# A change to a kernel

A Trainium2 kernel in Tile. Each change is traced through the code before it is run; then its result is given, and at the end why.

## The inputs

From the reference program:

~~~python
D_MODEL = 1024
BATCH = 1
SEQ = 128
DEPTH = 1
DEC_BATCH = 1
DEC_SEQ = 1024
PAST_LEN = 128
GRID_W = 64
MLA_HEADS = 8
Q_RANK = 384
KV_RANK = 256
NOPE_DIM = 64
ROPE_DIM = 32
MLA_V_DIM = 64
ROPE_BASE = 10000.0
Q_BLOCK = 128
MLA_SCALE = (NOPE_DIM + ROPE_DIM) ** -0.5
MLSTM_HEADS = 4
MLSTM_DK = 128
MLSTM_DV = 256
MLSTM_CHUNK = 64
FFN_HIDDEN = ((8 * D_MODEL // 3 + 255) // 256) * 256
EPS = 1e-6
IN_SIZES = (Q_RANK, KV_RANK, ROPE_DIM,
            MLSTM_HEADS * MLSTM_DK, MLSTM_HEADS * MLSTM_DK, MLSTM_HEADS * MLSTM_DV,
            4 * MLSTM_HEADS, MLSTM_HEADS * MLSTM_DV, 2 * D_MODEL)
N_IN = Q_RANK + KV_RANK + ROPE_DIM + 2 * MLSTM_HEADS * MLSTM_DK + 2 * MLSTM_HEADS * MLSTM_DV + 4 * MLSTM_HEADS + 2 * D_MODEL
kernel_name = "hybrid_mla_mlstm_diffusion_step"
~~~

The reference program's inputs, by name, type and shape:

~~~text
x_prompt: float32 [1, 128, 1024]
x_sample: float32 [1, 1024, 1024]
cache_ckv: float32 [1, 1, 128, 256]
cache_krope: float32 [1, 1, 128, 32]
state_C: float32 [1, 1, 2, 4, 256, 128]
state_n: float32 [1, 1, 2, 4, 128]
state_m: float32 [1, 1, 2, 4]
c: float32 [1, 1024]
c_ctx: float32 [1024]
w_mod: float32 [1, 1024, 6144]
b_mod: float32 [1, 6144]
g_norm_mix: float32 [1, 1024]
w_in: float32 [1, 1024, 5808]
b_gates: float32 [1, 16]
g_q_norm: float32 [1, 384]
w_uq: float32 [1, 384, 768]
g_kv_norm: float32 [1, 256]
w_ukv: float32 [1, 256, 1024]
g_mlstm_norm: float32 [1, 1024]
w_o_mla: float32 [1, 512, 1024]
w_o_mlstm: float32 [1, 1024, 1024]
w_out: float32 [1, 1024, 1024]
g_norm_ffn: float32 [1, 1024]
w_ffn_in: float32 [1, 1024, 5632]
w_ffn_out: float32 [1, 2816, 1024]
g_final: float32 [1024]
~~~

## The kernel

This version passes the check below. Parts that the changes do not touch are left out, as marked.

~~~python
import contextlib
import numpy as np
import concourse.bass as bass
import concourse.tile as tile
from concourse import mybir
from concourse.masks import make_identity
F32 = mybir.dt.float32
R32 = mybir.dt.float32r
I32 = mybir.dt.int32
AF = mybir.ActivationFunctionType
ALU = mybir.AluOpType
AX = mybir.AxisListType
# ... lines 13 to 19 left out
T = TP + TS
NCH = T // P
CW = 384
# ... lines 23 to 27 left out
HA = 8
# ... lines 29 to 46 left out
class K:
# ... lines 48 to 51 left out
    def nm(self, s):
        self.n += 1
        return f"{s}_{self.n}"
    def hi(self, out, in_, scale=None):
        if scale is None:
# ... lines 57 to 62 left out
    PB = {("ps1", "mm"): 6, ("ps1", "mx"): 2,
          ("ps2", "mm"): 2, ("ps2", "p1"): 4, ("ps2", "p3"): 2, ("ps3", "mx"): 3, ("ps3", "st"): 2, ("ps3", "pv"): 2, ("ps3", "mm"): 1, ("ps4", "mm"): 6, ("ps4", "m6"): 2}
    def bank(self, pool, tag):
        return pool.tile([P, 512], F32, name=self.nm(tag), tag=tag, bufs=self.PB[(pool.name, tag)])
    def load_w(self, src, kt, w, bufs=None):
        nc = self.nc
        n = kt * w
        raw = self.wp.tile([P, n], F32, name=self.nm("wr"), tag="wr", bufs=self.wb[0])
        nc.sync.dma_start(raw, src)
        h = self.wp.tile([P, n], R32, name=self.nm("wh"), tag="wo", bufs=self.wb[1])
        l = self.wp.tile([P, n], R32, name=self.nm("wl"), tag="wo", bufs=self.wb[1])
        self.hi(h, raw)
        self.lo(l, raw, h)
        return (h.rearrange("p (k f) -> p k f", k=kt), l.rearrange("p (k f) -> p k f", k=kt))
    def mm3(self, out, lhs, rhs, first, last):
        mm = self.nc.tensor.matmul
        mm(out, lhs[0], rhs[0], start=first, stop=False)
        mm(out, lhs[0], rhs[1], start=False, stop=False)
        self.pe = mm(out, lhs[1], rhs[0], start=False, stop=last).ins
    def gemm_tile(self, w, x, evac, pool, tag, chunks=CHUNKS, m=P, f0=0):
        kt = len(x)
        for ci, (c0, cw) in enumerate(chunks):
            ps = self.bank(pool, tag)
# ... lines 86 to 101 left out
    def rsqrt(self, ssq, width, n, pool):
# ... lines 103 to 108 left out
        for _ in range(3):
# ... lines 110 to 113 left out
    def row_rstd(self, rbc, acc, n, pool, pp, tag, chunks=CHUNKS):
        nc = self.nc
        for c0, cw in chunks:
            nt = -(-cw // P)
            at = [min(i * P, cw - P) for i in range(nt)]
            st = self.bank(pp, tag)
            for i in range(nt):
                nc.tensor.matmul(st[:, i:i + 1], acc[:, c0 + at[i]:c0 + at[i] + P], self.ones[:, 0:1],
                                 start=True, stop=True)
            r = pool.tile([P, nt], F32, name=self.nm("r"), tag="rs_o")
            self.rstd(r, st[:, :nt], nt, n, pool)
# ... lines 125 to 127 left out
            bc = self.bank(pp, tag)
# ... lines 129 to 140 left out
    def modulate(self, raw, t, sc, sh, k):
        nc = self.nc
        nc.vector.tensor_scalar(raw[:, :TP], t[:, :TP], sc[:, k, 0:1], sh[:, k, 0:1], op0=ALU.mult, op1=ALU.add)
        nc.vector.tensor_scalar(raw[:, TP:], t[:, TP:], sc[:, k, 1:2], sh[:, k, 1:2], op0=ALU.mult, op1=ALU.add)
# ... lines 145 to 171 left out
    def dram(self):
# ... lines 173 to 181 left out
        self.d_qn = t([HA * NOPE, T], F32, name="d_qn")
        self.d_qr = t([HA * ROPE, T], F32, name="d_qr")
        self.d_ko = t([HA * NOPE, NK], F32, name="d_ko")
        self.d_vo = t([HA, P, NCH + 1, AV], F32, name="d_vo")
# ... lines 186 to 191 left out
    def wstream(self, specs, ahead=2, prime=False):
        raws = []
        def load(i):
            src, kt, w = specs[i]
            raw = self.wp.tile([P, kt * w], F32, name=self.nm("wr"), tag="wr", bufs=self.wb[0])
            self.nc.sync.dma_start(raw, src)
            raws.append(raw)
# ... lines 199 to 202 left out
        for i, (_, kt, w) in enumerate(specs):
# ... lines 204 to 210 left out
    def tick(self, n=1):
        while n and self.q:
            try:
                next(self.q[0])
# ... lines 215 to 224 left out
    def rows(self, rbc, acc, n, pool, pp, tag):
# ... lines 226 to 229 left out
        st = self.bank(pp, tag)
        for i in range(nt):
            nc.tensor.matmul(st[:, i:i + 1], acc[:, at[i]:at[i] + P], self.ones[:, 0:1], start=True, stop=True)
        r = pool.tile([P, nt], F32, name=self.nm("r"), tag="rs_o")
        self.rstd(r, st[:, :nt], nt, n, pool)
        yield
        for b in range(0, nt, 2):
# ... lines 237 to 241 left out
            bc = self.bank(pp, tag)
# ... lines 243 to 251 left out
    def inputs(self):
        es = contextlib.ExitStack
        rb, ps, mm = es(), es(), es()
        self.q = []
        self.stores = []
        self.arB = rb.enter_context(self.pool("arB", side="right"))
# ... lines 258 to 263 left out
        pp = self.pp = ps.enter_context(self.tc.tile_pool(name="ps1", bufs=1, space=PSUM, reuse_waits="tile"))
# ... lines 265 to 268 left out
        self.sp = mm.enter_context(self.pool("u"))
        self.mp = mm.enter_context(self.pool("m"))
# ... lines 271 to 288 left out
        self.z2(mm)
    def start(self, vp):
        nc, a, pp = self.nc, self.a, self.pp
# ... lines 292 to 308 left out
        def gemv(b, q, w):
            if q == 0:
                gb[b] = self.bank(pp, "mx")[0:2]
            for k in range(2):
                nc.tensor.matmul(gb[b], self.silc[:, 2 * q + k, :], w[:, k], start=q + k == 0, stop=q + k == 4)
        def params(b):
# ... lines 315 to 317 left out
            pm = self.bank(pp, "mx")[:, 0:8].rearrange("p (f j) -> p f j", j=2)
# ... lines 319 to 335 left out
        for _ in self.rows(rbc, acc, D, sp, pp, "mm"):
            pass
# ... lines 338 to 341 left out
        loadv = lambda h, j: wv.__setitem__((h, j), next(vws))
# ... lines 343 to 379 left out
        def vmm(h, c, k):
            if k == 0:
                ps[c] = self.bank(pp, "mm")
# ... lines 383 to 408 left out
        for h in range(HM):
            for grp in (GA, GB):
                for k in range(KD):
                    if h == 0 and grp is GA and k < 4:
# ... lines 413 to 415 left out
                    if grp is GB and k in (3, 7) and h + 1 < HM:
                        loadv(h + 1, k // 4)
                    if h and grp is GA:
# ... lines 419 to 452 left out
    def z_lat(self, x):
# ... lines 454 to 456 left out
        def lat_pair(names, ws, sq, acc):
            def dst(g):
# ... lines 459 to 461 left out
                return [R[nm][:, col(j, g)] for nm, _ in names for j in range(2)]
            def done(g):
                for nm, _ in names:
# ... lines 465 to 479 left out
    def norm(self, zs, acc, off, row):
        nc = self.nc
        yield from self.rows(acc, acc, len(zs) * P, self.sp, self.pp, "mx")
# ... lines 483 to 489 left out
    def z_qk(self, h, x):
        nc, a, pp = self.nc, self.a, self.pp
# ... lines 492 to 497 left out
        def rest():
            q, k = t
            nc.sync.dma_start(self.d_q[:, :, h, :].rearrange("c p t -> p c t"), q.rearrange("p (c t) -> p c t", c=NCH))
            for n, (c0, cw) in enumerate(CHUNKS):
                m = cw // P
                sb = self.bank(pp, "mx")
                tb = self.bank(pp, "mx")
# ... lines 505 to 509 left out
                st = self.M(4 if (h + n) % 2 else 2, [P, 2, CW], "sst")
                for j, src in enumerate((sb, tb)):
                    nc.scalar.activation(st[:, j], src[:, :cw], AF.Copy, scale=KSCALE)
                    nc.sync.dma_start(self.d_s[c0 // P:c0 // P + m, :, j, h * P:(h + 1) * P].rearrange("c p t -> p c t"),
                                      st[:, j].rearrange("p (c t) -> p c t", c=m))
# ... lines 515 to 586 left out
    def gates(self):
        nc, a, o, pp = self.nc, self.a, self.o, self.pp
        V, S = nc.vector, nc.scalar
        M = self.M(4, [P, T], "g")
# ... lines 591 to 595 left out
        I, F, A, U, L, Z, N, E = (g() for _ in range(8))
# ... lines 597 to 622 left out
        for r, st, _ in dirs:
            V.tensor_tensor_scan(A[r][:, ::st], self.ones[r], F[r][:, ::st], 0.0, op0=ALU.mult, op1=ALU.add)
        yield
        V.scalar_tensor_tensor(I, I, bi, A, op0=ALU.add, op1=ALU.subtract)
        for r, st, _ in dirs:
            V.tensor_tensor_scan(F[r][:, ::st], Z[r], I[r][:, ::st], NEG, op0=ALU.add, op1=ALU.max)
        nc.gpsimd.memset(GB, 0.0)
        for r, _, e in dirs:
# ... lines 631 to 636 left out
        ps = self.bank(pp, "mx")
# ... lines 638 to 648 left out
        ps = self.bank(pp, "mx")
# ... lines 650 to 661 left out
        for r, _, e in dirs:
# ... lines 663 to 668 left out
        tp = self.bank(pp, "mx")
# ... lines 670 to 672 left out
        db = self.bank(pp, "mx")
        nc.tensor.matmul(db[:, 0:NR], self.ones[0:NR], Z[:, 0:NR], start=True, stop=True)
        S.copy(self.dec, db[:, 0:NR])
    def lat_kv(self):
        self.ckv = []
        raw = []
        for f, (sh, sl) in enumerate(((3, 5), (2, 4))):
            h, l = self.M(sh, [P, T], "lh", R32), self.M(sl, [P, T], "ll", R32)
            self.ckv.append((h, l))
            for c0, cw in CHUNKS:
                raw.append((f, slice(c0, c0 + cw)))
        ld = []
        for n in range(len(raw) + 2):
            if n < len(raw):
                w = self.bp.tile([P, CW], F32, name=self.nm("wl"), tag="sr" if n % 2 else "mj")
                self.nc.sync.dma_start(w, self.d_lat[raw[n][0]][:, raw[n][1]])
                ld.append(w)
            if n >= 2:
                (h, l), c, w = self.ckv[raw[n - 2][0]], raw[n - 2][1], ld[n - 2]
# ... lines 692 to 694 left out
    def stage(self):
        if self.half is None:
            self.sn = 1 - self.sn
            self.half = self.M(self.sn, [P, 2, GT], "st")
# ... lines 699 to 702 left out
    def proj(self):
# ... lines 704 to 709 left out
        w = next(ws)
        cc, cch, ccl = (self.sp.tile([P, 2, P], dt, name=n, tag="u2", bufs=self.ub)
                        for n, dt in (("cc", F32), ("cch", R32), ("ccl", R32)))
        nc.sync.dma_start(cc, a["c_ckv"])
        self.hi(cch, cc)
        self.lo(ccl, cc, cch)
        cckv = [(cch[:, k], ccl[:, k]) for k in range(2)]
        ckv = self.ckv
        for p in range(4):
            t = None
            def put(ps, c0, cw):
                nc.scalar.copy(t[:, c0 % GT:c0 % GT + cw], ps[:, :cw])
            for i, ch in enumerate(self.HC):
                if i % 2 == 0:
                    t = self.stage()
                self.gemm_tile(w, ckv, put, *self.fps, chunks=[ch])
                if i % 2:
                    self.store(self.d_ko[p * P:(p + 1) * P, ch[0] - HT:ch[0] + HT], t)
                if i == 1:
                    wn = next(ws)
                yield
            t = self.sp.tile([P, TP], F32, name=self.nm("kc"), tag="u2", bufs=self.ub)
            self.gemm_tile(w, cckv, put, *self.fps, chunks=[(0, P)])
            self.store(self.d_ko[p * P:(p + 1) * P, T:], t)
            w = wn
            yield
        for g in range(2):
            for i in range(NCH + 1):
                x, c = (ckv, i * P) if i < NCH else (cckv, 0)
                ps = self.bank(*self.fps)
                for k in range(2):
                    self.mm3(ps[:, :256], (x[k][0][:, c:c + P], x[k][1][:, c:c + P]), (w[0][:, k, :], w[1][:, k, :]),
                             k == 0, k == 1)
                if i % 2 == 0:
                    v = self.stage()[:, 0:4 * P].rearrange("p (h c v) -> p h c v", h=4, c=2)
                nc.scalar.copy(v[:, :, i % 2], ps[:, :256].rearrange("p (h v) -> p h v", h=4))
                if i % 2:
                    self.store(self.d_vo[4 * g:4 * g + 4, :, i - 1:i + 1, :].rearrange("h p c v -> p h c v"), v)
                if i == 4:
                    wn = next(ws)
                yield
            w = wn
        for b in range(2):
            zq = []
            for f in range(3):
                t = self.M(2 + f, [P, 2, GT], "zq", R32)
                zq.append((t[:, 0], t[:, 1]))
                for j in range(2):
                    zr = self.sp.tile([P, HT], F32, name=self.nm("zr"), tag="u2", bufs=self.ub)
                    nc.sync.dma_start(zr, self.d_lat[2 + f][:, b * GT + j * HT:b * GT + (j + 1) * HT])
                    c = slice(j * HT, (j + 1) * HT)
                    self.hi(t[:, 0, c], zr)
                    self.lo(t[:, 1, c], zr, t[:, 0, c])
            cs = self.M(5, [P, 2, GT], "cs")
            nc.sync.dma_start(cs, a["ropeq"][:, :, b * GT:(b + 1) * GT])
            def evac(ps, c0, cw):
                nc.scalar.activation(t[:, c0:c0 + cw], ps[:, :cw], AF.Copy, scale=SCALE)
            for p in range(4):
                t = self.stage()
                for i, ch in enumerate(self.HC[:2]):
                    self.gemm_tile(w, zq, evac, *self.fps, chunks=[ch])
                    if i == 0:
                        wn = next(ws)
                    yield
                self.store(self.d_qn[p * P:(p + 1) * P, b * GT:(b + 1) * GT], t)
                w = wn
            for p in range(2):
                t = self.stage()
                for i, (c0, cw) in enumerate(self.HC[:2]):
                    r = [self.sp.tile([P, HT], F32, name=self.nm("rp"), tag="u2", bufs=self.ub) for _ in range(2)]
                    for e in range(2):
                        self.gemm_tile(w, zq, lambda ps, c0, cw: nc.vector.tensor_mul(r[e], ps[:, :cw], cs[:, e, c0:c0 + cw]),
                                       *self.fps, chunks=[(c0, cw)], f0=e * P)
                        if e == 0 and i == 0:
                            wn = next(ws, None)
                        yield
                    nc.gpsimd.tensor_tensor(t[:, c0:c0 + cw], r[0], r[1], op=ALU.add)
                self.store(self.d_qr[p * P:(p + 1) * P, b * GT:(b + 1) * GT], t)
                w = wn
    def fill(self, n=1):
        with self.tc.issue_after(self.pe):
# ... lines 791 to 798 stand in the diff
        with self.pool("ml", side="right") as mp, self.tc.tile_pool(name="ps2", bufs=1, space=PSUM, reuse_waits="tile") as pp:
            self.fps = (pp, "mm")
            self.neg = mp.tile([P, 2, P], F32, name="neg")
            nc.sync.dma_start(self.neg, a["neg"])
            steps = [(d, 0, False, d == 1) for d in range(2)]
            for t in range(8):
                steps.append((0, 1 + t, True, t >= 4))
                steps.append((1, 8 - t, True, t >= 4))
            n = len(steps)
            ld, fr, po = {}, {}, {}
            self.hb, self.Vt = {}, {}
            C = None
            for i in range(-3, n + 1):
                def load(i=i):
                    if i + 3 < n:
                        ld[i + 3] = self.mload(i + 3, *steps[i + 3], mp)
                    self.flush(2)
                if i < 0:
                    load()
                if i == -2:
                    self.fill(self.FILL[0])
                if i == n - self.END:
                    self.fill(99)
                    self.flush()
# ... lines 823 to 830 stand in the diff
                if 0 <= i + 1 < n:
                    work, fr[i + 1] = self.mfront(*steps[i + 1], *ld.pop(i + 1))
                    side.append(work)
                if i - 1 >= 0 and po[i - 1]:
                    side.append(self.mpost(steps[i - 1][1], *po.pop(i - 1), mp, pp))
                if i == -1:
                    C = mp.tile([P, 8, VW], F32, name="C")
                    nc.sync.dma_start(C, a["st_C"])
                if 0 <= i < n:
                    po[i] = self.mback(*steps[i], *fr.pop(i), C, mp, pp, side, load)
                for w in side:
                    for _ in w:
                        pass
            self.flush()
    def mload(self, i, d, c, carried, second, mp):
        nc = self.nc
        eng = nc.gpsimd if i < 1 else nc.sync
        N = mp.tile([P, HM, P], F32, name=self.nm("N"), tag="N", bufs=4)
        eng.dma_start(N, self.d_nm[0, d, :, c].partition_broadcast(P))
        S = mp.tile([P, 2, HM * P], F32, name=self.nm("S"), tag="S", bufs=4)
        eng.dma_start(S, self.d_s[c])
        Q = W = None
        if c not in self.Vt:
            V = self.Vt[c] = mp.tile([P, HM, VW], F32, name=f"V{c}")
            nc.gpsimd.memset(V[:, :, DV:VW], 1.0)
            eng.dma_start(V[:, :, 0:DV], self.d_v[c])
        if carried:
            Q = mp.tile([P, HM, P], F32, name=self.nm("Q"), tag="Q", bufs=4)
            eng.dma_start(Q, self.d_q[c])
            W = self.wp.tile([P, HM, P], F32, name=self.nm("W"), tag="ws", bufs=3)
            eng.dma_start(W, self.d_nm[1, d, :, c].partition_broadcast(P))
        return S, N, Q, W
    def mfront(self, d, c, carried, second, S, E, Q, W):
        nc = self.nc
        G = nc.gpsimd
        r = 64 * d + c
        h4 = lambda t: t.rearrange("p (h t) -> p h t", h=HM)
        last = c == (NCH - 1 if d == 0 else 1)
        K = None if last else h4(S[:, 1])
        def work():
            G.tensor_tensor(E, E, self.neg[:, d:d + 1, :].broadcast_to([P, HM, P]), op=ALU.add)
            if carried:
                G.tensor_tensor(Q, Q, W, op=ALU.mult)
            yield
            for h in range(HM):
                nc.scalar.activation(E[:, h], E[:, h], AF.Exp, bias=self.tok[:, 2, r + 9 * h:r + 9 * h + 1])
            if not last:
                G.tensor_tensor(K, K, self.tok[:, 1, r:r + 28:9].unsqueeze(2).broadcast_to([P, HM, P]), op=ALU.mult)
            yield
            nc.vector.tensor_mul(E, E, h4(S[:, 0]))
        return work(), (E, Q, K)
    def mback(self, d, c, carried, second, A, Q, K, C, mp, pp, side, load):
        nc = self.nc
        r0 = 64 * d + c
        if second:
            out = self.hb[c]
        else:
            out = self.hb[c] = mp.tile([P, HM, DV], F32, name=self.nm("h"), tag="h", bufs=8)
        V = self.Vt[c]
        ssq = mp.tile([P, HM], F32, name=self.nm("ssq"), tag="ssq", bufs=2)
        den = mp.tile([P, HM, 1], F32, name=self.nm("den"), tag="den", bufs=2)
        Co = None if carried else mp.tile([P, HM, VW], F32, name=self.nm("Co"), tag="Co", bufs=2)
        mm = nc.tensor.matmul
        for h in range(HM):
            r = 4 * d + h
            if h % 2 == 0:
                pd = pp.tile([P, 2, 512], F32, name=self.nm("p1"), tag="p1", bufs=2)
            p1 = pd[:, h % 2, :VW]
            self.pe = mm(p1, A[:, h], V[:, h], start=True, stop=not carried).ins
            if carried:
                mm(p1, Q[:, h], C[:, r], start=False, stop=True)
            if K is not None:
                p3 = self.bank(pp, "p3")[:, :VW]
                self.pe = mm(p3, K[:, h], V[:, h], start=True, stop=True).ins
                if carried:
                    nc.vector.scalar_tensor_tensor(C[:, r], C[:, r], self.dec[:, r0 + 9 * h:r0 + 9 * h + 1], p3,
                                                   op0=ALU.mult, op1=ALU.add)
                else:
                    nc.scalar.copy(Co[:, h], p3)
            self.fill(self.FILL[1 + h])
            if h == 0:
                load()
            for w in side:
                next(w, None)
            if h % 2 == 1:
                dn, dh = pd[:, :, DV], den[:, h - 1:h + 1, 0]
                nc.vector.scalar_tensor_tensor(dh, dn, -1.0, self.tok[:, 0, r0 + 9 * h - 9:r0 + 9 * h + 1:9], op0=ALU.mult, op1=ALU.max)
                nc.vector.tensor_tensor(dh, dn, dh, op=ALU.max)
                nc.vector.reciprocal(dh, dh)
                for i in (h - 1, h):
                    if second:
                        nc.vector.scalar_tensor_tensor(out[:, i], pd[:, i % 2, 0:DV], den[:, i], out[:, i], op0=ALU.mult, op1=ALU.add)
                    else:
                        nc.scalar.activation(out[:, i], pd[:, i % 2, 0:DV], AF.Copy, scale=den[:, i])
        if not carried:
            self.store(self.o["C"][d], Co)
        return (out, ssq) if second else None
    def mpost(self, c, out, ssq, mp, pp):
        nc = self.nc
        sgs = []
        for g in range(2):
            sgs.append(mp.tile([P, 4, P], F32, name=self.nm("sg"), tag="sg", bufs=4))
            nc.sync.dma_start(sgs[g], self.d_z[4 * g:4 * g + 4, :, c * P:(c + 1) * P].rearrange("f p t -> p f t"))
        for h in range(HM):
            s = mp.tile([P, DV], F32, name=self.nm("hsq"), tag="hsq")
            nc.scalar.activation(s, out[:, h], AF.Square, accum_out=ssq[:, h:h + 1])
        yield
        r = self.rsqrt(ssq, HM, DV, mp)
        yield
        for h in range(HM):
            nc.scalar.activation(out[:, h], out[:, h], AF.Copy, scale=r[:, h:h + 1])
        yield
        for g in range(2):
            tp = self.bank(pp, "mm")
            for i in range(4):
                f = 4 * g + i
                nc.tensor.transpose(tp[:, i * P:(i + 1) * P], out[:, f // 2, (f % 2) * P:(f % 2 + 1) * P], self.ident)
            sl = slice(4 * g, 4 * g + 4)
            sg = sgs[g]
            nc.vector.tensor_mul(sg, sg, tp.rearrange("p (f t) -> p f t", f=4))
            self.store(self.d_hm[sl, :, c * P:(c + 1) * P].rearrange("f p t -> p f t"), sg)
            yield
    def operands(self, pool):
        q = pool.tile([QK + 1, 2, T], R32, name=self.nm("q"))
        k = pool.tile([QK + 1, 2, NK], R32, name=self.nm("k"))
        v = pool.tile([P, NCH + 1, P], R32, name=self.nm("v"))
        self.nc.gpsimd.dma_start(k[QK:], self.a["row"])
        self.nc.gpsimd.dma_start(q[QK:, 1], self.a["row"][:, 1, 0:T])
        return q, k, v
    def head_load(self, h):
        G, hp = self.nc.sync if h else self.nc.gpsimd, self.hp
        q = hp.tile([QK, T], F32, name=self.nm("rq"), tag="rq")
        k = hp.tile([QK, NK], F32, name=self.nm("rk"), tag="rk")
        v = self.wp.tile([P, NCH + 1, AV], F32, name=self.nm("rv"), tag="wr", bufs=self.wb[0])
        G.dma_start(q[0:64], self.d_qn[h * 64:(h + 1) * 64])
        G.dma_start(q[64:96], self.d_qr[h * 32:(h + 1) * 32])
        G.dma_start(k[0:64], self.d_ko[h * 64:(h + 1) * 64])
        G.dma_start(k[64:96, 0:T], self.d_kpe)
        G.dma_start(k[64:96, T:], self.a["c_kr"])
        G.dma_start(v, self.d_vo[h])
        return q, k, v
    def head_split(self, h, raw):
        q, k, v = self.sets[h % 2]
        rq, rk, rv = raw
        for o, r, n in ((q, rq, T // 3), (k, rk, NK // 4)):
            for c in range(0, r.shape[-1], n):
                s = slice(c, c + n)
                self.hi(o[0:QK, 0, s], r[:, s])
                self.lo(o[0:QK, 1, s], r[:, s], o[0:QK, 0, s])
                yield 1
        self.hi(v[:, :, 0:AV], rv)
        self.lo(v[:, :, AV:], rv, v[:, :, 0:AV])
        yield 1
    SLOTS = 5
    LAG = 2
    def attention(self):
        tc, nc, a = self.tc, self.nc, self.a
        with tc.tile_pool(name="at", bufs=1, reuse_waits="tile") as ap, \
                tc.tile_pool(name="ps3", bufs=1, space=PSUM, reuse_waits="tile") as pp:
            self.ap, self.pp = ap, pp
            self.sets.append(self.operands(ap))
            self.onr = ap.tile([P, AV], R32, name="onr")
            self.hi(self.onr, self.ones[:, 0:AV])
            self.sel = ap.tile([P, 3 * P], R32, name="selr")
            for i, x in enumerate((0.0, 1.0, 0.0)):
# ... lines 996 to 1014 stand in the diff
                    self.scores(U, c)
                    late.append((U, c))
                    for _ in range(2 if U["nc"] > 1 else 9):
                        next(nxt, None)
                    while len(late) > self.LAG:
                        self.values(*late.pop(0))
                    if self.post and next(self.post[0], 0) == 0:
# ... lines 1022 to 1030 stand in the diff
                        if next(side[0], 0) == 0:
                            side.pop(0)
                    if n > N0:
                        p += NOM / (NS - N0)
                        while p >= 1:
                            p -= 1
                            with tc.issue_after(self.pe):
                                next(self.om, None)
                for _ in nxt:
                    pass
            for x in late:
                self.values(*x)
            for g in self.post:
                for _ in g:
                    pass
            for _ in self.om:
                pass
    def hm_load(self):
        raw = []
        for k in range(KD + 1):
            if k < KD:
                raw.append(self.hp.tile([P, T], F32, name=self.nm("rh"), tag=("rq", "rk")[k % 2]))
                self.nc.sync.dma_start(raw[k], self.d_hm[k])
            if k == 0:
                yield 1
            else:
                t = self.ap.tile([P, 2, T], R32, name=f"hm{k}")
                for j in range(2):
                    s = slice(j * GT, (j + 1) * GT)
                    self.hi(t[:, 0, s], raw[k - 1][:, s])
                    self.lo(t[:, 1, s], raw[k - 1][:, s], t[:, 0, s])
                self.hm.append((t[:, 0], t[:, 1]))
                yield 1
    def o_mlstm(self):
        nc = self.nc
        ws = self.wstream([(self.a["w_om"][f], KD, P) for f in range(KD)], 2, prime=True)
        next(ws)
        yield
        for f in range(KD):
            w = next(ws)
            for c0, cw in CHUNKS:
                ps = self.bank(self.pp, "mm")
                for k in range(KD):
                    x = self.hm[k]
                    self.mm3(ps[:, :cw], (w[0][:, k], w[1][:, k]), (x[0][:, c0:c0 + cw], x[1][:, c0:c0 + cw]), k == 0, k == KD - 1)
                    if k % 2 and k < KD - 1:
                        yield
                z = self.ap.tile([P, CW], F32, name=self.nm("t2"), tag="t2", bufs=1)
                nc.scalar.copy(z[:, :cw], ps[:, :cw])
                nc.sync.dma_start(self.d_t2[f, :, c0:c0 + cw], z[:, :cw])
                yield
    def maxima(self, h, b):
        nc, pp = self.nc, self.pp
        q, k, _ = self.sets[h % 2]
        if b is None:
            q0, nt, k0, kc, nk = 0, 1, 0, P, 1
        else:
            q0, nt, k0, kc, nk = TP + 256 * b, 2, TP, CW, 3
        sm = self.ap.tile([P, 8], F32, name=self.nm("sm"), tag="sm", bufs=3)
        mr = self.ap.tile([P, 2], R32, name=self.nm("mr"), tag="mr", bufs=3)
        for t in range(nt):
            for j in range(nk):
                s = self.bank(pp, "mx")
                nc.tensor.matmul(s[:, :kc], q[0:QK, 0, q0 + t * P:q0 + (t + 1) * P], k[0:QK, 0, k0 + j * kc:k0 + (j + 1) * kc],
                                 start=True, stop=True)
                nc.vector.tensor_reduce(sm[:, 3 * t + j:3 * t + j + 1], s[:, :kc], axis=AX.X, op=ALU.max, negate=True)
                yield
            if nk > 1:
                nc.vector.tensor_reduce(mr[:, t:t + 1], sm[:, 3 * t:3 * t + 3], axis=AX.X, op=ALU.min)
            else:
                nc.vector.tensor_copy(mr[:, 0:1], sm[:, 0:1])
        r = self.bank(pp, "mx")
        for t in range(nt):
            nc.tensor.matmul(r[0:1, 0:256], mr[:, t:t + 1], self.sel[:, P - t * P:3 * P - t * P], start=t == 0, stop=t == nt - 1)
        nc.scalar.copy(q[QK:, 0, q0:q0 + nt * P], r[0:1, 0:nt * P])
        yield
    def unit(self, h, b):
        if b is None:
            return dict(h=h, q0=0, n=P, kb=[0], nc=1, P={})
        return dict(h=h, q0=TP + 256 * b, n=256, kb=list(range(1, NCH + 1)), nc=self.SLOTS, P={})
    def scores(self, U, c):
        nc, ap = self.nc, self.ap
        q, k, _ = self.sets[U["h"] % 2]
# ... lines 1114 to 1116 left out
        st = self.bank(self.pp, "st").rearrange("p (m q) -> p m q", m=2)
        for e, i in enumerate(kb):
            ks = slice(i * P, (i + 1) * P)
            self.mm3(st[:, e, :n], (k[:, 0, ks], k[:, 1, ks]), (q[:, 0, qs], q[:, 1, qs]), True, True)
        p = self.wp.tile([P, 2, 256], F32, name=self.nm("p"), tag="ws", bufs=3)
        nc.scalar.activation(p[:, :m, :n], st[:, :m, :n], AF.Exp)
# ... lines 1123 to 1141 left out
    def values(self, U, c):
# ... lines 1143 to 1145 left out
        if c == 0:
            U["pv"] = self.bank(self.pp, "pv")
        pv = U["pv"]
        ph, pl = U["P"].pop(c)
        for e, i in enumerate(kb[2 * c:2 * c + 2]):
            nc.tensor.matmul(pv[:, :n], v[:, i], ph[:, e, :n], start=c + e == 0, stop=False)
            self.pe = nc.tensor.matmul(pv[:, :n], v[:, i], pl[:, e, :n], start=False, stop=i == kb[-1]).ins
# ... lines 1153 to 1155 left out
    def output(self, U):
        nc, ap = self.nc, self.ap
        h, n, pv = U["h"], U["n"], U["pv"]
        nt = n // P
        yield 1
        for t in range(nt):
            nc.tensor.matmul(pv[:, 256 + t:257 + t], U["sum"][:, 0, t * P:(t + 1) * P], self.ones[:, 0:1], start=True, stop=True)
        rd = ap.tile([P, 2], F32, name=self.nm("rd"), tag="rd", bufs=2)
        nc.vector.reciprocal(rd[:, :nt], pv[:, 256:256 + nt])
# ... lines 1165 to 1173 left out
        for e in range(2):
            nc.tensor.matmul(pv[0:AV, 256:256 + n], self.onr[:, 0:AV], dg[:, e, :nt].rearrange("p t q -> p (t q)"),
                             start=e == 0, stop=e == 1)
        t2 = ap.tile([AV, 256], F32, name=self.nm("av"), tag="av", bufs=2)
        nc.scalar.copy(t2[:, :n], pv[AV:, :n])
        nc.vector.tensor_add(t2[:, :n], t2[:, :n], pv[0:AV, :n])
        nc.vector.tensor_mul(t2[:, :n], t2[:, :n], pv[0:AV, 256:256 + n])
# ... lines 1181 to 1185 left out
    def take(self, shape, name, dt=R32, pool=None):
        i = next(i for i, s in enumerate(self.slots) if pool is None or s[0].name == pool)
# ... lines 1188 to 1193 left out
    def merge(self):
# ... lines 1195 to 1197 left out
        pp = self.pp = es.enter_context(tc.tile_pool(name="ps4", bufs=1, space=PSUM, reuse_waits="tile"))
# ... lines 1199 to 1201 left out
        yp = es.enter_context(pool("y", side="right"))
        self.slots = [(yp, f"y{i}") for i in range(16)]
        halves = [(i * HT, HT) for i in range(4)]
        y = [[self.take([P, 2, GT], "y") for _ in range(KD)] for g in range(2)]
        with pool("ma") as ap:
# ... lines 1207 to 1211 left out
            for f in range(KD):
# ... lines 1213 to 1226 left out
                self.gemm_tile(w, att, evac, pp, "mm", chunks=halves)
        ar = es.enter_context(pool("ar"))
        self.sp = es.enter_context(pool("st"))
# ... lines 1230 to 1233 left out
        raw = self.w_out(0, y[0])
        h2 = self.h2_ops(0, *raw)
        raw = self.w_out(1, y[1])
        self.h2 = [h2, self.h2_ops(1, *raw)]
    def w_out(self, g, y):
        nc, a, sp = self.nc, self.a, self.sp
        blk = [[self.take([P, 4, HT], "x1", F32) for _ in range(2)] for _ in range(2)]
        acc = sp.tile([P, GT], F32, name=self.nm("acc"), tag="uu", bufs=3)
        ops = [(y[k][0][:, 0], y[k][0][:, 1]) for k in range(KD)]
        for f in range(KD):
# ... lines 1244 to 1251 left out
            self.gemm_tile(w, ops, evac, self.pp, "mm", chunks=[(0, HT), (HT, HT)])
# ... lines 1253 to 1334 left out
    def pair(self, src, x, groups, dst, done, free=None, mid=None, tick=0):
# ... lines 1336 to 1344 left out
        for i, w in enumerate(self.w_ops(*r)):
# ... lines 1346 to 1348 left out
            for g in groups:
                h, l = x(nm, g)
                b = self.bank(self.pp, "mm")[:, :HT]
# ... lines 1352 to 1392 left out
    def ffn(self):
        nc, a, sp, pp = self.nc, self.a, self.sp, self.pp
# ... lines 1395 to 1399 left out
        for c0, cw in CHUNKS:
# ... lines 1401 to 1415 left out
            for f in range(KD):
# ... lines 1417 to 1420 left out
                ps = self.bank(pp, "mm")
# ... lines 1422 to 1444 left out
def layout(inp):
# ... lines 1446 to 1486 left out
    uq = g["w_uq"][0].reshape(QR, HA, QK)
    d["w_uqn"] = tiles(uq[:, :, :NOPE].reshape(QR, HA * NOPE))
    d["w_uqr"] = tiles(np.concatenate([uq[:, :, NOPE:].reshape(QR, 2, P), uq[:, :, NOPE + swap].reshape(QR, 2, P)], 2)
                       .reshape(QR, 512), 256)
    ukv = g["w_ukv"][0].reshape(KVR, HA, NOPE + AV)
    d["w_uk"] = tiles(ukv[:, :, :NOPE].reshape(KVR, HA * NOPE))
    d["w_uv"] = tiles(ukv[:, :, NOPE:].reshape(KVR, HA * AV), 256)
# ... lines 1494 to 1540 left out
~~~

## The check

Each version is built for the chip and then run in the instruction-level simulator with its race detector on. The run must end, and the outputs must be finite and agree with the reference within bounds. A version can fail by a data race, a semaphore race, a deadlock, NaN or inf, wrong values, a read of memory that it has not written, or a refusal by the build. The simulator fills memory that was never written with NaN and refuses most reads of bytes that still belong to an earlier tile. Tile gives a tile its slot at its first write; tiles of one tag take their slots in the order in which the code first writes them, while other ready work may be reordered; a deadlock over slots is found when the kernel is built.

## Change 1, to the kernel above

~~~diff
--- before.py
+++ after.py
@@ -791,8 +791,8 @@
             for _ in range(n):
                 next(self.big, None)
         self.flush(2)
-    FILL = (20, 1, 1, 0, 1)
-    END = 2
+    FILL = (24, 1, 1, 0, 1)
+    END = 4
     def z2(self, mm):
         tc, nc, a = self.tc, self.nc, self.a
         self.big = self.proj()
@@ -823,8 +823,8 @@
                     mm.close()
                     self.h0 = contextlib.ExitStack()
                     self.hp = self.h0.enter_context(self.pool("h0"))
+                    self.raw = self.head_load(0)
                     self.sets = [self.operands(self.hp)]
-                    self.raw = self.head_load(0)
                     self.om = self.o_mlstm()
                     next(self.om)
                 side = [self.head_split(0, self.raw)] if i == n - 1 else []
@@ -996,19 +996,25 @@
                 self.hi(self.sel[:, i * P:(i + 1) * P], self.ident, x)
             self.hm = []
             hml = self.hm_load()
-            next(hml)
+            for tag in ("mm", "pv", "st", "mx"):
+                self.bank(pp, tag)
             side = []
             units = [(h, b) for h in range(HA) for b in (0, 1, 2, 3, None)]
             for _ in self.maxima(*units[0]):
                 pass
             late, self.post = [], []
             n = p = 0
-            NS, N0, NOM = HA * (4 * self.SLOTS + 1), 13, 86
+            NS, N0, NOM = HA * (4 * self.SLOTS + 1), 15, 86
             for i, (h, b) in enumerate(units):
                 if b == 0 and h + 1 < HA:
                     if h:
                         self.raw = self.head_load(h + 1)
                         side.append(self.head_split(h + 1, self.raw))
+                if b is None:
+                    for g in side:
+                        for _ in g:
+                            pass
+                    side = []
                 nxt = self.maxima(*units[i + 1]) if i + 1 < len(units) else iter(())
                 U = self.unit(h, b)
                 for c in range(U["nc"]):
@@ -1022,9 +1028,9 @@
                         self.post.pop(0)
                     n += 1
                     if i < 2:
-                        if n < 9:
+                        if n > 1:
                             next(hml, None)
-                        if n == 9:
+                        if n == 10:
                             self.raw = self.head_load(1)
                             side.append(self.head_split(1, self.raw))
                     elif side:
~~~

### Trace

1. The diff, in order.
- `FILL[0]` goes from 20 to 24: more steps of `proj` are traced at `i == -2`. Touches the stage tiles, tags `wr`, `wo`, `u2` and the ps2 tag `mm`.
- `END` goes from 2 to 4: `fill(99)`, `flush()`, `mm.close()`, the opening of `h0`, `head_load(0)` and the priming of `o_mlstm` move from i = 16 to i = 14.
- `head_load(0)` comes before `operands(self.hp)`: the order of `rq`, `rk` and q, k, v in `h0` changes.
- `next(hml)` goes; four `self.bank(pp, tag)` calls come, for ps3 tags `mm`, `pv`, `st`, `mx`.
- `N0` goes from 13 to 15.
- At `b is None`, `side` is drained and rebound.
- `hml` is stepped for `n > 1`; `head_load(1)` moves to `n == 10`.

2. Sizes. T = 1152 and NCH = 9; `range(4)` of HT and two of GT cover T, so HT = 288 and GT = 576. Yields of `proj` in the printed part: 4·(4+1) = 20 for the keys, 2·10 = 20 for the values, 2·(8+8) = 32 for the queries, 72 in all (lines 704 to 709 are left out).

3. `FILL[0] = 24`. The 20 old steps end the key loop; the new four are g = 0, i = 0..3. They take `stage()` at i = 0 and 2 and store at i = 1 and 3. Could a deferred store starve a stage slot, since `fill` calls `flush(2)` only after its loop? The old 20 steps already take eight half stages and four `kc` tiles before that flush; the new ones add two halves of the same kind, so the rotation is no new kind. The bodies of `store` and `flush` are left out. The slot wait falls on a store whose data is written earlier; nothing printed makes that store depend on the new tile. `w` at g = 0 is the `wn` taken at p = 3, i = 1; the next is taken at i = 4, after step 24. Names are all bound: `cckv` and `ckv` precede the loops, `v` is made at even i.

4. `END = 4`. Steps number n = 2 + 16 = 18. Steps of `proj` taken before i = 14: 24 + 14·(1+1+0+1) = 66; six printed ones remain and `fill(99)` takes them all. Before the change it was 20 + 16·3 = 68 with four left. `flush()` then issues the pending stores before `mm.close()`. Later calls of `fill` reach `next(self.big, None)` on an exhausted generator.

5. Who uses the closed pools `u` and `m` after i = 14? `mload` uses `mp` (the `ml` pool) and `self.wp`; `mfront` allocates nothing; `mback` and `mpost` take `mp` and `pp` as arguments, and `rsqrt` gets `mp`. Only `proj` used `self.sp` and `self.M`, and it has ended.

6. Does `ml` grow after `h0` opens? At i = 14, `mload(17)` is still to come, in `load()` of `mback`. V tiles are keyed by c: 0 from step 0, 1..4 and 8..5 by t = 3, so all nine exist. `S`, `N`, `Q`, `h`, `sg`, `hsq` and `Co` have all been seen: step 1 is `second`, so even the `mpost` tags exist at i = 2. `h0` stood beside `ml` before as well, so the space peak has the same members.

7. `head_load(0)` on the gpsimd queue reads `d_qn`, `d_qr`, `d_ko` and `d_vo`, all stored by `proj` and flushed just above. A DMA that reads what an earlier DMA wrote needs the first one's completion semaphore, per the Trainium skill's DMA page; Tile tracks this RAW. Can that wait close a cycle through GpSimd? The awaited stores depend on `proj` work traced earlier, its `nc.gpsimd.tensor_tensor` included; the later mask adds of `mfront` are behind, and no store of `proj` needs them. No cycle shows.

8. Tag `wr` between i = 14 and 17: v0 is held until `head_split(0)` at i = 17, and the primed weights of `o_mlstm` follow it. No other `wr` tile is made in that window, `W` being in `ws`. The write order (v0, om weights, v1) is the old one.

9. The swap with `operands`. `head_load` touches only `self.hp` and `self.wp`, both set before it. `self.sets` is first read at i = 17 in `head_split` and by `sets.append` in `attention`. Only addresses in `h0` and the order of independent gpsimd DMAs change.

10. The four bank calls. They fill 1+2+2+3 = 8 banks, exactly PSUM. Each result is dropped and never written. A slot is given at the first write, so the dropped tile of `mm` (one buffer) should hold nothing when `o_mlstm` writes the next one. Nothing reads them, so no NaN. What they can alter is which bank a tag gets over ps2's old tiles, and the reuse waits follow from that.

11. `hml`. It yields nine times: k = 0 loads, k = 1..7 load and convert, k = 8 converts raw 7. Unit 0 has n = 1..5 and unit 1 has n = 6..10, both with i < 2. Calls fall on n = 2..10, nine, against 1 + 8 before. At n = 10 the ninth call converts `raw[7]` and appends `hm[7]`; then `head_load(1)` takes `rq` and `rk`. With one buffer each: raw 2 (`rq`) comes at call 3 while raw 0 was converted in call 2; raw 6 (`rq`) is converted in call 8 and raw 7 (`rk`) in call 9, ahead of head 1's loads. The first raw follows the split of head 0, traced in z2. `d_hm` is stored and flushed at the end of z2.

12. Is `hm` complete before `o_mlstm` reads it? With `N0 = 15`, p gains 86/153 = 0.56 from n = 16, so the first `next(self.om)` is at n = 17, and `hm` has eight entries after n = 10. About 86 of 96 remaining yields are taken in the loop; the closing `for _ in self.om` takes the rest.

13. Head 1's split against its reader. `head_split` yields 3 + 4 + 1 = 8. It is stepped at i = 2 and 3, n = 11..20, ten calls, done at n = 18 and popped at n = 19. `maxima(1, 0)` is built at i = 4, after the drain. For h = 1, the load at b = 0 has 20 trips before `b is None`. At the last head `side` is empty. The drain is therefore a no-op that only guarantees the order. `v1` in `wr` is held to n = 18 as before, while the third om weight is asked for at n = 17 instead of 15, in the same tag order.

14. Weighing. Counts close everywhere: `proj` ends before its pools close, `hml` ends in the very trip that loads head 1, and each split precedes its maxima. The riskiest new access is the ninth `hml` conversion at n = 10 next to `head_load(1)` on the same tags; the line order `next(hml, None)` before `if n == 10` closes it. What stays uncertain is the builder's handling of unwritten bank tiles, and the unseen `store`/`flush` with four more steps. The forecast is a pass.

Verdict before the run: it passes the check (chance of passing: 86 in 100).

### Result

The version passed the check.

## Why change 1 passed

A near version read memory that it had not written, or went out of bounds:

~~~text
RuntimeError: Attempt to read data for sbuf tensor k_1514_9159 (id: 979) accessed memory that's potentially conflicting with
  - N_1323_8271 (line 848, 
~~~

From that version to this one:

~~~diff
--- before.py
+++ after.py
@@ -1011,4 +1011,9 @@
                         self.raw = self.head_load(h + 1)
                         side.append(self.head_split(h + 1, self.raw))
+                if b is None:
+                    for g in side:
+                        for _ in g:
+                            pass
+                    side = []
                 nxt = self.maxima(*units[i + 1]) if i + 1 < len(units) else iter(())
                 U = self.unit(h, b)
@@ -1023,8 +1028,8 @@
                         self.post.pop(0)
                     n += 1
-                    if i < 3:
-                        if n >= 4 and n < 13:
+                    if i < 2:
+                        if n > 1:
                             next(hml, None)
-                        if n == 13:
+                        if n == 10:
                             self.raw = self.head_load(1)
                             side.append(self.head_split(1, self.raw))
~~~

The easiest place to break is the split of head 1 against its first reader. `head_split` needs 3 + 4 + 1 = 8 calls, and `maxima(1, 0)` is built and stepped in unit i = 4, before that unit's own side step.

Here `if n == 10:` queues the split, and `elif side:` steps it from i = 2. Ten trips, n = 11 to 20, fall before unit 4, so the split ends at n = 18 and is popped by the ninth call, at n = 19. `if b is None:` then drains whatever is left in `side` before `nxt` is made; for head 1 it finds nothing.

The near version had neither protection. It queued the split at n = 13 and skipped side steps while `i < 3`, so only n = 16 to 20 ran: five calls, three q chunks and two k chunks. `for _ in range(2 if U["nc"] > 1 else 9)` then ran all seven steps of `maxima(1, 0)`, which read k to its last column. The last two `NK // 4` chunks were unwritten, and some of those bytes still belonged to an old `N` tile of the `ml` pool. The message names a k tile against `N`. The k of `sets[0]` was split in full at the end of `z2`, while `ml` was still open, so this k is `sets[1]`.

The rule is in the code and the stated check: in traced order, the writes must precede the read.

On a chip. No chip run of this version is shown, and a pass in the simulator leaves that open.

The trace in hindsight. The forecast was right. Step 13 decided it: 8 yields, ten trips, finished at n = 18, and `maxima(1, 0)` built after the drain. Two statements are false. Step 13 counts ten calls of the split; the generator is popped at n = 19, `side` is empty at n = 20, and only nine calls are made, which changes nothing in its conclusion. Step 14 speaks of "the ninth `hml` conversion at n = 10"; it is the ninth call and the eighth conversion, since the k = 0 call only loads. Step 14 also ranked that access as the riskiest, while the near run failed at the split that step 13 had closed. The pass settles in the simulator the doubts over the four unwritten bank tiles and over the unprinted `store` and `flush` with four more steps. Steps 3 and 4 rested partly on those left-out bodies, and step 12 on left-out chunk lists.

To carry over. When a generator that writes an operand is started later or stepped in fewer units, count its calls up to the point where the reading generator is stepped, and compare them with its yields; a drain, if one is used, must stand before that point.
